# Two-layer transformer trunk with several attention types and feed-forward blocks

A Trainium2 kernel in Tile, and a series of changes to it. Each change is traced through the code, then its result is given.

The kernel runs an even layer (latent and differential attention), an odd layer and feed-forward blocks over 512 rows of width 1024. Weights stream from HBM through `Weights`, which splits each block into a high and a low F32R part held in a five-slot pool. Attention is software-pipelined by `skewed`: units pass through score, transpose and value stages and, in differential attention, a normalise stage, with projections as fillers between them. TensorE writes eight PSUM banks shared out by tag, VectorE and ScalarE read them, and GpSimd computes the reciprocal root-mean-squares. Order comes from tracked accesses to tiles and slots, and in the even layer's output projection from `tc.manual_schedule`, which keeps four engines in written order.

## The inputs

The reference program's inputs, by name, type and shape:

~~~text
x: float32 [1, 512, 1024]
ev_pre_g: float32 [1, 1024]
ev_w_in: float32 [1, 1024, 1952]
ev_cq_g: float32 [1, 256]
ev_w_uq: float32 [1, 256, 768]
ev_ckv_g: float32 [1, 128]
ev_w_ukv: float32 [1, 128, 1024]
ev_lam_q1: float32 [1, 64]
ev_lam_k1: float32 [1, 64]
ev_lam_q2: float32 [1, 64]
ev_lam_k2: float32 [1, 64]
ev_subln_g: float32 [1, 128]
ev_w_out: float32 [1, 1024, 1024]
ev_post_g: float32 [1, 1024]
od_pre_g: float32 [1, 1024]
od_w_in: float32 [1, 1024, 3072]
od_w_out: float32 [1, 512, 1024]
od_post_g: float32 [1, 1024]
ffn_pre_g: float32 [2, 1024]
ffn_w_up: float32 [2, 1024, 5632]
ffn_conv_w: float32 [2, 3, 5632]
ffn_conv_b: float32 [2, 5632]
ffn_w_down: float32 [2, 2816, 1024]
ffn_post_g: float32 [2, 1024]
~~~

## The kernel

This version passes the check below. Parts that the changes do not touch are left out, as marked.

~~~python
import math
from contextlib import ExitStack
import numpy as np
import concourse.bass as bass
import concourse.tile as tile
from concourse import mybir
F32 = mybir.dt.float32
F32R = mybir.dt.float32r
BF16 = mybir.dt.bfloat16
AF = mybir.ActivationFunctionType
ALU = mybir.AluOpType
PSUM = bass.MemoryType.PSUM
SYNC = mybir.DependencyInfo(mybir.DependencyClass.Sync, mybir.DependencyReason.DATA)
P = 128
S = 512
D = 1024
NT = S // P
KD = D // P
EPS = 1e-6
BIG = 1e30
FF = 2816
NF = FF // P
HF = NF // 2
LAM_INIT = 0.8 - 0.6 * math.exp(0.0)
WARM = 16
TURN = 4
ORDER = (3, 2, 1, 0)
LATER = (0, 1, 2, 3, 4, 5, 6, 7, 10, 8, 9)
PAIRED = [f for k in range(HF) for f in (k, HF + k)]
TAIL = 4
class Weights:
# ... lines 32 to 35 left out
    def load(self):
        src, w = self.units[len(self.raws)]
        raw = self.raw_pool.tile([P, 1024], F32, tag="wraw", name="wraw", bufs=3)
        self.nc.sync.dma_start(raw[:, :w], src)
        self.raws.append(raw)
    def _emit(self):
        n = len(self.made)
        if callable(self.units[n]):
            self.raws.append(None)
            self.made.append(self.units[n]())
            return
        if len(self.raws) == n:
# ... lines 48 to 51 left out
        self.split(h, l, raw, w)
        self.made.append((h, l))
    def pair(self):
        return (self.pool.tile([P, 1024], F32R, tag="wh", name="wh"),
                self.pool.tile([P, 1024], F32R, tag="wl", name="wl"))
# ... lines 57 to 59 left out
    def ahead(self, n):
        while len(self.made) < min(len(self.units), n):
            self._emit()
    def next(self):
        self.ahead(self.pos + self.depth)
        r = self.made[self.pos]
        self.made[self.pos] = None
        self.pos += 1
        return r
def trunk(tc, A, out):
    nc = tc.nc
    PE, ACT, DVE, POOL = nc.tensor, nc.scalar, nc.vector, nc.gpsimd
    with ExitStack() as top:
        cst = top.enter_context(tc.tile_pool(name="cst", bufs=1))
        glob = top.enter_context(tc.tile_pool(name="glob", bufs=1))
        wpool = top.enter_context(tc.tile_pool(name="wpool", bufs=5))
        chp = top.enter_context(tc.tile_pool(name="chp", bufs=2))
        gap = top.enter_context(tc.tile_pool(name="gap", bufs=1))
        GAP = 32
        def spacer(pool, w):
            POOL.memset(pool.tile([P, w], F32, tag="spacer", name="spacer", bufs=1)[:, 0:1], 0.0)
        pp = top.enter_context(tc.tile_pool(name="pp", bufs=1, space=PSUM))
        BANKS = {"a": 3, "s": 2, "t": 1, "o": 1, "n": 1}
        def bank(tag, name, *shape):
            t = pp.tile([P, S], F32, tag=tag, name=name, bufs=BANKS[tag])
            if not shape:
                return t[:]
            n = math.prod(shape)
            names = "abc"[:len(shape)]
            return t[:, :n].rearrange(f"p ({' '.join(names)}) -> p {' '.join(names)}",
                                      **dict(zip(names, shape)))
        dpool = top.enter_context(tc.tile_pool(name="dram", bufs=1, space=bass.MemoryType.DRAM))
        tc_dram = [dpool.tile([S, D], F32, tag=f"spill{n}", name=f"spill{n}") for n in range(2)]
        X = [glob.tile([P, D], F32, tag=f"X{i}", name=f"X{i}") for i in range(NT)]
        lead = cst.tile([P, 80], F32, tag="lead", name="lead")
        POOL.memset(lead[:, 0:1], 0.0)
        ident = cst.tile([P, P], F32, tag="ident", name="ident")
        epst = cst.tile([P, 4], F32, tag="epst", name="epst")
        mhalf = cst.tile([P, 4], F32, tag="mhalf", name="mhalf")
        spacer(gap, GAP)
        def load_x(i):
            nc.sync.dma_start(X[i][:], A["x"][i * P:(i + 1) * P, :])
        load_x(3)
        zero = chp.tile([P, P], F32, tag="s", name="zero")
# ... lines 104 to 130 left out
        W = Weights(nc, wpool, units, 5)
        def gain(name, row):
            g = glob.tile([P, D], F32, tag="gain", name="gain", bufs=2)
# ... lines 134 to 138 left out
        def rstd(ms, more=None):
            n = ms.shape[1]
            v = chp.tile([P, 4], F32, tag="rv", name="rv", bufs=4)
            r = chp.tile([P, 4], F32, tag="rr", name="rr", bufs=4)
            POOL.tensor_tensor(v[:, :n], ms, epst[:, :n], ALU.add)
            if more is not None:
                POOL.tensor_tensor(v[:, :n], v[:, :n], more, ALU.add)
            POOL.tensor_tensor(r[:, :n], v[:, :n], mhalf[:, :n], ALU.pow)
            return r
        def mean_square(src):
            w = src.shape[1]
            junk = chp.tile([P, D], BF16, tag="junk", name="junk", bufs=1)
            ms = chp.tile([P, 1], F32, tag="ms", name="ms", bufs=4)
            ACT.activation(junk[:, :w], src, AF.Square, scale=w ** -0.5, accum_out=ms[:])
            return rstd(ms[:])
        def new_xnT():
            return (glob.tile([P, KD, S], F32R, tag="xh", name="xh"),
                    glob.tile([P, KD, S], F32R, tag="xl", name="xl"))
        def normalise(i, g, xnT, tags, xn=None):
            r = mean_square(X[i][:])
            if xn is None:
                xn = chp.tile([P, D], F32, tag="s", name="xn")
# ... lines 161 to 163 left out
        def turned(i, xnT, tags, xn):
            def turn():
                for n, k0 in enumerate((0, 4)):
                    tp = bank(tags[n], "tp", 4, P)
                    for k in range(4):
                        PE.transpose(tp[:, k], xn[:, (k0 + k) * P:(k0 + k + 1) * P], ident[:])
                    d = (slice(None), slice(k0, k0 + 4), slice(i * P, (i + 1) * P))
                    split(xnT[0][d], xnT[1][d], tp)
            return turn
        def part_of(t, ms, n, a, g, between=None, dve_first=False):
# ... lines 174 to 178 left out
            def product():
                DVE.tensor_tensor(o, a, g[:, c], ALU.mult)
            if dve_first:
                product()
            junk = chp.tile([P, D], BF16, tag="junk", name="junk", bufs=1)
# ... lines 184 to 188 left out
        def begin(pool=None, tag="s"):
            return ((pool or chp).tile([P, D], F32, tag=tag, name="t", **({"bufs": 2} if tag in ("z", "sp") else {})),
                    begin_sum())
        def begin_sum():
            return chp.tile([P, 2], F32, tag="ms", name="ms2", bufs=4)
# ... lines 194 to 212 left out
        def skewed(units, fillers=(), every=1):
            depth = max(len(u) for u in units)
            state = [None] * len(units)
            fillers = list(fillers)
            for step in range(len(units) + depth - 1):
                if fillers and step % every == every - 1:
                    fillers.pop(0)()
                for d in range(depth):
                    n = step - d
                    if 0 <= n < len(units) and d < len(units[n]):
                        state[n] = units[n][d](state[n])
            for f in fillers:
                f()
# ... lines 226 to 230 left out
        def down_weights(layer, sp, g_tile, t2):
# ... lines 232 to 234 left out
            def sub(o, a, b):
                DVE.tensor_tensor(o, a, b, ALU.subtract)
            def add(o, a, b):
                DVE.tensor_tensor(o, a, b, ALU.add)
            def raw(pool, tag, k, c=slice(0, 2 * S)):
                r = pool.tile([P, 1024], F32, tag=tag, name="wraw", bufs=3)
                nc.sync.dma_start(r[:, :c.stop - c.start], src[k, :, c])
                return r
            def unit(n):
                if n < 2 * HF:
# ... lines 245 to 254 left out
                    else:
                        b = held.pop(k)
                        if k == 3:
                            t = glob.tile([P, KD, S], F32, tag="xh", name="t2")
# ... lines 259 to 277 left out
        def ffn(layer, xnT, pending, final):
            with ExitStack() as es:
                fp = es.enter_context(tc.tile_pool(name=f"fp{layer}", bufs=1, reuse_waits="tile"))
                sp = es.enter_context(tc.tile_pool(name=f"fs{layer}", bufs=3, reuse_waits="tile"))
                cw = fp.tile([P, NF, 2, 4], F32, tag="cw", name="cw")
                nc.sync.dma_start(cw[:], A["ffn_conv"][layer])
                g_tile = lambda: (fp.tile([P, 1024], F32R, tag="gh", name="gh", bufs=HF),
                                  fp.tile([P, 1024], F32R, tag="gl", name="gl", bufs=HF))
# ... lines 286 to 303 left out
                def home(key):
                    if key not in homes:
                        pool, tag = {"X": (glob, key), "g": (glob, "gain"), "s": (chp, "s"), "x": (glob, "xl")}[key[0]]
                        if key == "xl":
                            homes[key] = pool.tile([P, KD, S], F32, tag=tag, name="hold")[:].rearrange("p a b -> p (a b)")
                            t2.update({j: homes[key][:, 1024 + j * S:1024 + (j + 1) * S] for j in range(3)})
                        else:
                            homes[key] = pool.tile([P, 1024], F32, tag=tag, name="hold", bufs=2 if key[0] in "gs" else 1)
# ... lines 312 to 320 left out
                for n, f in enumerate(PAIRED):
                    y = sp.tile([P, 2, S], F32, tag="y", name="y")
# ... lines 323 to 390 left out
                uu = sp.tile([P, 2, S], F32, tag="y", name="uu")
# ... lines 392 to 395 left out
                PLAN = {"a": (lambda s: 3 - 2 * s, 0, 0), "b": (lambda s: 5 - s, 0, 1), "c": (lambda s: 2 - 2 * s, 1, 0)}
# ... lines 397 to 400 left out
                for n in range(HF - TAIL):
# ... lines 402 to 407 left out
                    if n == 2:
                        g_post = gain("ffn_post_g", layer)
                        if not final:
                            g_next = gain("od_pre_g", 0)
                    if n == 4:
                        for z in range(2):
                            early_q.append(begin(sp, "y"))
                            part_of(*early_q[z], 1, uu[:, z], g_post)
                    if n == 5:
                        for i in ORDER:
                            X[i] = glob.tile([P, D], F32, tag=f"X{i}", name=f"X{i}")
                            nc.sync.dma_start(X[i][:], spill[i * P:(i + 1) * P, :])
                while len(later) < HF:
                    split_later()
                ws = [[W.next(), W.next()] for _ in range(TAIL)]
                nx = None if final else new_xnT()
                turns = []
                if final:
                    with tc.manual_schedule(engines={DVE.engine, ACT.engine, POOL.engine}):
                        for s in range(2):
                            def bank_done(m):
# ... lines 429 to 431 left out
                            i, j = 3 - 2 * s, 2 - 2 * s
                            t, ms = begin()
                            part_of(t, ms, 0, bank_done("a"), g_post)
                            part_of(t, ms, 1, (uu[:, s], bank_done("b")), g_post)
                            r = rstd(ms[:, 0:1], ms[:, 1:2])
                            if s == 0:
                                store(i, t, r, out)
                            tq, mq = early_q[s]
                            part_of(tq, mq, 0, (uu[:, s], bank_done("c")), g_post,
                                    (lambda: store(i, t, r, out)) if s else None)
                            store(j, tq, rstd(mq[:, 1:2], mq[:, 0:1]), out)
                    return None, []
                def close(i, cs, at=None):
                    turns.append(normalise(i, g_next, nx, "tn", residual(i, cs, g_post, None, at)))
                for s in range(2):
                    for m in "abc":
# ... lines 448 to 456 left out
        def even():
            with ExitStack() as es:
                ap = es.enter_context(tc.tile_pool(name="ea", bufs=1, reuse_waits="tile"))
                dqk = [ap.tile([P, 2, S], F32, tag=f"dqk{h}", name=f"dqk{h}") for h in range(4)]
                dq, dk = [t[:, 0] for t in dqk], [t[:, 1] for t in dqk]
                dv = ap.tile([P, NT, 512], F32, tag="dv", name="dv")
                oM = (ap.tile([P, 4, S], F32R, tag="omh", name="omh"),
                      ap.tile([P, 4, S], F32R, tag="oml", name="oml"))
# ... lines 465 to 471 left out
                def softmax_negated(sc, ps, table, n, bufs, reads=None):
                    s = sc.tile([P, S], F32, tag="s", name="s", bufs=bufs)
                    st = sc.tile([P, 2], F32, tag="st", name="st", bufs=6)
                    m = DVE.tensor_tensor_reduce(out=s[:, :n], in0=ps, in1=table, scale=1.0, scalar=3e38,
                                                 op0=ALU.add, op1=ALU.min, accum_out=st[:, 0:1])
                    if reads is not None:
                        reads.append(m.ins.name)
                    ACT.activation(s[:, :n], s[:, :n], AF.Exp, bias=st[:, 0:1], scale=-1.0,
                                   accum_out=st[:, 1:2])
                    return s, st
                def transposed(sc, s, nb, on_act, tag, bufs=3):
                    tp = bank(tag, "tpp", 4, P)
                    for j in range(nb):
                        PE.transpose(tp[:, j], s[:, j * P:(j + 1) * P], ident[:])
                    pt = sc.tile([P, 4, P], F32, tag="pt", name="pt", bufs=bufs)
                    if on_act:
# ... lines 488 to 491 left out
                with ExitStack() as e1:
                    mp = e1.enter_context(tc.tile_pool(name="em", bufs=1, reuse_waits="tile"))
                    mq = [mp.tile([P, S], F32, tag=f"mq{h}", name=f"mq{h}") for h in range(8)]
                    mk = [mp.tile([P, S], F32, tag=f"mk{h}", name=f"mk{h}") for h in range(8)]
                    mv = mp.tile([P, NT, 512], F32, tag="mv", name="mv")
# ... lines 497 to 499 left out
                    def diff_qk(h, z):
                        acc = bank("a", "aqk")
                        wh, wl = W.next()
                        for k in range(KD):
                            mm3(acc, wh[:, k * P:(k + 1) * P], wl[:, k * P:(k + 1) * P],
                                xh[:, k], xl[:, k], k == 0, k == KD - 1)
                        if z == 0:
                            ACT.activation(dq[h], acc, AF.Copy, scale=-0.125)
                        else:
                            DVE.tensor_copy(dk[h], acc)
                    with ExitStack() as e2:
                        cp = e2.enter_context(tc.tile_pool(name="ec", bufs=1, reuse_waits="tile"))
                        cgain = cp.tile([P, 384], F32, tag="cgain", name="cgain")
                        rtab = cp.tile([P, NT, 2, 32], F32, tag="rtab", name="rtab")
                        qtab = cp.tile([P, 2, S], F32, tag="qtab", name="qtab")
                        cT = (cp.tile([P, 3, S], F32R, tag="cth", name="cth"),
                              cp.tile([P, 3, S], F32R, tag="ctl", name="ctl"))
                        wc = [W.next() for _ in range(4)]
                        nc.sync.dma_start(cgain[:, :256], A["ev_cq_g"][0:1, :].partition_broadcast(P))
                        nc.sync.dma_start(cgain[:, 256:], A["ev_ckv_g"][0:1, :].partition_broadcast(P))
                        nc.sync.dma_start(rtab[:], A["rope_tok"])
                        nc.sync.dma_start(qtab[:], A["rope_q"])
                        for i in ORDER:
# ... lines 523 to 530 left out
                            ctok = cp.tile([P, 4, P], F32, tag="ctok", name="ctok", bufs=2)
                            cf = ctok[:].rearrange("p a b -> p (a b)")
                            ra = cp.tile([P, 2, 32], F32, tag="ra", name="ra", bufs=2)
# ... lines 534 to 536 left out
                            DVE.tensor_tensor(ctok[:, 3].rearrange("p (a b) -> p a b", a=4),
                                              ra[:, 0:1].to_broadcast([P, 4, 32]),
                                              ra[:, 1:2].to_broadcast([P, 4, 32]), ALU.add)
                            DVE.scalar_tensor_tensor(cf[:, 0:256], a[:, 0:256], rq[:, 0:1], cgain[:, 0:256],
                                                     ALU.mult, ALU.mult)
# ... lines 542 to 544 left out
                            for k in range(4):
                                PE.transpose(tp[:, k], ctok[:, k], ident[:])
                            split(cT[0][:, :, t], cT[1][:, :, t], tp[:, 0:3])
                            ACT.copy(mk[0][64:128, t], tp[64:128, 3])
# ... lines 549 to 576 left out
                    sc = e1.enter_context(tc.tile_pool(name="esc", bufs=1, reuse_waits="tile"))
                    mmask = sc.tile([P, S], F32, tag="mmask", name="mmask")
                    nc.scalar.dma_start(mmask[:], A["mla_mask"])
                    def score(p2, i, z):
                        def f(_):
                            h, w = 2 * p2 + z, (i + 1) * P
                            s_ps = bank("s", "sps")
                            PE.matmul(s_ps[:, :w], mq[h][:, i * P:(i + 1) * P], mk[h][:, :w], start=True, stop=True)
                            s, st = softmax_negated(sc, s_ps[:, :w], mmask[:, 384 - i * P:], w, 3)
                            rd = sc.tile([P, 1], F32, tag="rd", name="rd", bufs=4)
                            DVE.reciprocal(rd[:], st[:, 1:2])
                            DVE.tensor_scalar(s[:, :w], s[:, :w], rd[:, 0:1], None, ALU.mult)
                            return s
                        return f
                    pts = {}
                    off = (0, 512, 896, 1152, 1280)
                    def turn(p2, i, z):
                        def f(s):
                            if i == 0:
                                pts[p2, z] = sc.tile([P, 1280], F32, tag="pt", name="pt", bufs=3)
                            pt = pts[p2, z]
                            tp = bank("tn"[z], "tpp", 4, P)
                            for j in range(i + 1):
                                PE.transpose(tp[:, j], s[:, j * P:(j + 1) * P], ident[:])
                            for j in range(0, i + 1, 2):
                                n = min(2, i + 1 - j)
                                c = off[j] + (i - j) * P
                                d = off[j + 1] - off[j] - P
                                o = pt[:, c:c + P] if n == 1 else pt[:, c:c + 2 * d].rearrange(
                                    "p (a b) -> p a b", a=2)[:, :, 0:P]
                                t = tp[:, j] if n == 1 else tp[:, j:j + 2]
                                if z:
                                    ACT.copy(o, t)
                                else:
                                    DVE.tensor_copy(o, t)
                        return f
                    def value(p2, i, z):
                        def f(_):
                            if i < NT - 1 or z == 0:
                                return
                            o = bank("o", "o")
                            for j in range(NT):
                                for y in range(2):
                                    h = 2 * p2 + y
                                    PE.matmul(o[y * 64:(y + 1) * 64, j * P:], mv[:, j, h * 64:(h + 1) * 64],
                                              pts[p2, y][:, off[j]:off[j + 1]], start=(j == 0), stop=(j == NT - 1))
                            split(oM[0][:, p2], oM[1][:, p2], o)
                        return f
                    wv = []
                    def diff_v(i):
                        if not wv:
                            wv.extend(W.next() for _ in range(4))
                        t = slice(i * P, (i + 1) * P)
                        a = bank("a", "av")
# ... lines 631 to 636 left out
                        else:
                            ACT.copy(dv[:, i], a)
                    skewed([[g(p2, i, z) for g in (score, turn, value)]
                            for p2 in range(4) for i in range(NT) for z in range(2)],
                           [lambda i=i: diff_v(i) for i in range(NT)], 100)
                sc = es.enter_context(tc.tile_pool(name="esd", bufs=1, reuse_waits="tile"))
                oD = (sc.tile([P, 4, S], F32R, tag="odh", name="odh"),
                      sc.tile([P, 4, S], F32R, tag="odl", name="odl"))
                subg = sc.tile([P, P], F32, tag="subg", name="subg")
                nc.scalar.dma_start(subg[:], A["ev_subln_g"][0:1, :].partition_broadcast(P))
                lamb = sc.tile([P, 4, 64], F32, tag="lamb", name="lamb")
                nc.scalar.dma_start(lamb[:], A["ev_lam"].partition_broadcast(P))
                reads = []
                neglam = sc.tile([P, 1], F32, tag="neglam", name="neglam")
                alibi = sc.tile([P, 4, S], F32, tag="alibi", name="alibi")
                nc.scalar.dma_start(alibi[:], A["alibi"])
                lj = sc.tile([P, 64], F32, tag="lj", name="lj")
                ls = sc.tile([P, 2], F32, tag="ls", name="ls")
                for z in range(2):
                    DVE.tensor_tensor_reduce(out=lj[:], in0=lamb[:, 2 * z], in1=lamb[:, 2 * z + 1], scale=1.0,
                                             scalar=0.0, op0=ALU.mult, op1=ALU.add, accum_out=ls[:, z:z + 1])
                le = sc.tile([P, 2], F32, tag="le", name="le")
                ACT.activation(le[:], ls[:], AF.Exp)
                ld = sc.tile([P, 1], F32, tag="ld", name="ld")
                DVE.tensor_tensor(ld[:], le[:, 1:2], le[:, 0:1], ALU.subtract)
                DVE.tensor_scalar(neglam[:], ld[:], -LAM_INIT, None, ALU.add)
                DVE.tensor_scalar(subg[:], subg[:], 1.0 - LAM_INIT, None, ALU.mult)
                g_post, g_next = gain("ev_post_g", 0), gain("ffn_pre_g", 0)
                wx = es.enter_context(tc.tile_pool(name="ewx", bufs=2, reuse_waits="tile"))
# ... lines 666 to 668 left out
                def pair():
                    if len(W2.made) < 2:
                        return make()
                    return [ap.tile([P, D], F32R, tag=f"dqk{n}", name="wo") for n in range(2)]
                W2.pair = pair
                wout = [W2.next() for _ in range(2)]
                nx = new_xnT()
                otoks, dens = {}, {}
                def score(h, i):
                    def f(_):
                        w = (i + 1) * P
                        if i == ORDER[0]:
                            otoks[h] = sc.tile([P, NT, P], F32, tag="otok", name="otok2", bufs=2)
                            dens[h] = sc.tile([P, 6, NT], F32, tag="den", name="den", bufs=2)
                        s_ps = [bank("s", "sps") for _ in range(2)]
                        with tc.high_priority():
                            for z in range(2):
                                r = slice(z * 64, (z + 1) * 64)
                                m = PE.matmul(s_ps[z][:, :w], dq[h][r, i * P:(i + 1) * P], dk[h][r, :w],
                                              start=True, stop=True)
                                if z:
                                    tc.keep_in_program_order(m)
                                else:
                                    for n in reads:
                                        tc.add_manual_dep(m.ins, n, SYNC, reason="both banks")
                        reads.clear()
                        (s2, st2), (s1, st1) = [softmax_negated(sc, s_ps[z][:, :w], alibi[:, h, 384 - i * P:], w, 5, reads)
                                                for z in (1, 0)]
                        v = dens[h][:, :, i:i + 1]
                        DVE.reciprocal(v[:, 0], st2[:, 1:2])
                        DVE.scalar_tensor_tensor(v[:, 1], v[:, 0], st1[:, 1:2], neglam[:], ALU.mult, ALU.mult)
                        DVE.scalar_tensor_tensor(s1[:, :w], s2[:, :w], v[:, 1], s1[:, :w], ALU.mult, ALU.add)
                        DVE.reciprocal(v[:, 2], st1[:, 1:2])
                        return s1
                    return f
                def turn(h, i):
                    return lambda s: transposed(sc, s, i + 1, i % 2, "t")
                def value(h, i):
                    def f(pt):
                        o = bank("o", "o", P)
                        for j in range(i + 1):
                            PE.matmul(o[:], pt[:, j], dv[:, j, h * P:(h + 1) * P], start=(j == 0), stop=(j == i))
                        v, otok = dens[h][:, :, i:i + 1], otoks[h]
                        DVE.tensor_scalar(otok[:, i], o[:], v[:, 2], None, ALU.mult)
                        jk = sc.tile([P, P], BF16, tag="jk", name="jk")
                        ACT.activation(jk[:], otok[:, i], AF.Square, scale=P ** -0.5, accum_out=v[:, 3])
                        return rstd(v[:, 3])
                    return f
                def norm(h, i):
                    def f(r):
                        o = otoks[h][:, i]
                        DVE.scalar_tensor_tensor(o, o, r[:, 0:1], subg[:], ALU.mult, ALU.mult)
                    return f
                def finish(h):
                    def f(_):
                        tp = bank("t", "tpo", NT, P)
                        for i in range(NT):
                            PE.transpose(tp[:, i], otoks[h][:, i], ident[:])
                        split(oD[0][:, h], oD[1][:, h], tp.rearrange("p a b -> p (a b)"))
                    return f
                def normed(i, r, t):
                    for c in (slice(0, S), slice(S, D)):
                        DVE.scalar_tensor_tensor(t[:, c], X[i][:, c], r[:, 0:1], g_next[:, c], ALU.mult, ALU.mult)
                BANK = {3: "aa", 2: "an", 1: "ss", 0: "aa"}
                accs = {}
                def project(i, half, part):
                    q = slice(i * P, (i + 1) * P)
                    if i not in accs:
                        accs[i] = [bank(tag, "ao") for tag in BANK[i]]
                    o = (oM, oD)[part]
                    while len(wout) < 4 * part + 4:
                        wout.append(W.next())
                    terms = [(o[0][:, k, q], o[1][:, k, q], *wout[4 * part + k]) for k in range(4)]
                    row_product(accs[i], terms, part == 0, part == 1, (half,))
                units = []
                for h in range(4):
                    for i in ORDER:
                        st = [score(h, i), turn(h, i), value(h, i), norm(h, i)]
                        if i == ORDER[-1]:
                            st.append(finish(h))
                        units.append(st)
                fillers = [lambda h=h, z=z: diff_qk(h, z) for h in range(1, 4) for z in range(2)]
                last = fillers.pop()
                fillers.append(lambda: (last(), wout.append(W2.next())))
                early = [(i, half) for i in (3, 2) for half in range(2)]
                fillers += [lambda i=i, half=half: project(i, half, 0) for i, half in early]
                skewed(units, fillers, 2)
                wout.extend(W.next() for _ in range(4))
                norms, turns = [], []
                with tc.manual_schedule(engines={PE.engine, DVE.engine, ACT.engine, POOL.engine}):
                    for n, i in enumerate(ORDER):
                        t, ms = begin() if n < 2 else (ap.tile([P, D], F32, tag=f"dqk{n}", name="t"), begin_sum())
                        for half in range(2):
                            for part in range(2):
                                if part or (i, half) not in early:
                                    project(i, half, part)
                            if half == 0:
                                part_of(t, ms, 0, accs[i][0], g_post, dve_first=True)
                                if n > 1:
                                    turns.pop(0)()
                                if n:
                                    j, tj = norms.pop()
                                    rj = mean_square(X[j][:])
                        part_of(t, ms, 1, accs[i][1], g_post)
                        r = rstd(ms[:, 0:1], ms[:, 1:2])
                        if n:
                            normed(j, rj, tj)
                        DVE.scalar_tensor_tensor(X[i][:], t[:], r[:, 0:1], X[i][:], ALU.mult, ALU.add)
                        norms.append((i, t))
                        turns.append(turned(i, nx, "to" if n < 2 else "na", t))
                    r = mean_square(X[i][:])
                def turn_next():
# ... lines 781 to 783 left out
        def odd(xnT, pending):
            xh, xl = xnT
            with ExitStack() as es:
                ap = es.enter_context(tc.tile_pool(name="oa", bufs=1, reuse_waits="tile"))
                cq = [ap.tile([P, S], F32, tag=f"cq{u}", name=f"cq{u}") for u in range(6)]
                ck = [ap.tile([P, S], F32, tag=f"ck{u}", name=f"ck{u}") for u in range(6)]
                cv = ap.tile([P, NT, 256], F32, tag="cv", name="cv")
                cv12 = ap.tile([P, 4, 512], F32, tag="cv12", name="cv12")
                tab12 = ap.tile([P, 2, 4, P], F32, tag="tab12", name="tab12")
                nc.scalar.dma_start(tab12[:], A["dil_tab12"])
                oS = (ap.tile([P, 2, S], F32R, tag="osh", name="osh"),
                      ap.tile([P, 2, S], F32R, tag="osl", name="osl"))
                ob = ap.tile([P, 4, 4, 66], F32, tag="ob", name="ob")
                on = ap.tile([P, NT, 4, 66], F32, tag="on", name="on")
                sb = es.enter_context(tc.tile_pool(name="sb", bufs=1, reuse_waits="tile"))
                sq, sk = [[t[:, u] for u in range(2)] for t in (sb.tile([P, 2, S], F32, tag="sq", name="sq"),
                                                                sb.tile([P, 2, S], F32, tag="sk", name="sk"))]
                sv = sb.tile([P, NT, 256], F32, tag="sv", name="sv")
                smask = sb.tile([P, S], F32, tag="smask", name="smask")
                tri = sb.tile([P, 2, P], F32R, tag="tri", name="tri")
                trif = sb.tile([P, 2, P], F32, tag="z", name="trif", bufs=2)
                nc.scalar.dma_start(smask[:], A["sb_mask"])
                nc.scalar.dma_start(trif[:], A["sb_tri"])
                DVE.tensor_copy(tri[:], trif[:])
                def proj_T(dst, scale, permuted, on_act):
                    acc = bank("a", "apt")
                    wh, wl = W.next()
                    for k in range(KD):
                        mm3(acc[:], wh[:, k * P:(k + 1) * P], wl[:, k * P:(k + 1) * P],
# ... lines 813 to 817 left out
                    if on_act:
                        ACT.activation(d, src, AF.Copy, scale=scale)
                    else:
                        DVE.tensor_scalar(d, src, scale, None, ALU.mult)
                def proj_V(dst):
                    ws = [W.next() for _ in range(2)]
                    def tile_V(i):
                        t = slice(i * P, (i + 1) * P)
# ... lines 826 to 836 left out
                for i in ORDER:
# ... lines 838 to 845 left out
                    st = sb.tile([P, 512], F32, tag="sp", name="vst", bufs=2)
# ... lines 847 to 857 left out
                def sb_scores(u):
                    zs = [sb.tile([P, 1280], F32, tag="z", name="z", bufs=2) for _ in range(2)]
# ... lines 860 to 871 left out
                    for z in zs:
                        sp = sb.tile([P, 1280], F32, tag="sp", name="sp", bufs=2)
# ... lines 874 to 880 left out
                def sb_weights(z, sp):
                    sh = sb.tile([P, 1280], F32R, tag="sh", name="sh")
                    sl = sb.tile([P, 1280], F32R, tag="sl", name="sl")
# ... lines 884 to 918 left out
                def score12(hp, rp):
                    def f(_):
                        zp = [bank("s", "z12", 2, 2, P) for _ in range(2)]
                        s = sb.tile([P, 2, 2, 2, P], F32, tag="z", name="s12", bufs=2)
                        nm = sb.tile([P, 2, 2], F32, tag="nm12", name="nm12", bufs=2)
                        for rr in range(2):
                            r = 2 * rp + rr
                            c = slice(r * P, (r + 1) * P)
                            for g in range(2):
                                u = 2 * (g + 1) + hp
                                for y in range(2):
                                    rw = slice(y * 64, y * 64 + 64)
                                    PE.matmul(zp[y][:, rr, g], cq[u][rw, c], ck[u][rw, c], start=True, stop=True)
                        for y in range(2):
                            h = 2 * hp + y
                            for rr in range(2):
                                r = 2 * rp + rr
                                for g in range(2):
                                    DVE.tensor_tensor_reduce(
                                        out=s[:, y, rr, g], in0=zp[y][:, rr, g], in1=tab12[:, g, h], scale=1.0,
                                        scalar=(3e38 if g == 0 else nm[:, y, rr:rr + 1]), op0=ALU.add, op1=ALU.min,
                                        accum_out=(nm[:, y, rr:rr + 1] if g == 0 else ob[:, r, h, 65:66]))
                                ACT.activation(s[:, y, rr], s[:, y, rr], AF.Exp, bias=ob[:, r, h, 65:66], scale=-1.0,
                                               accum_out=ob[:, r, h, 64:65])
                        return s
                    return f
                def turn12(hp, rp):
                    def f(s):
                        pt = sb.tile([P, 2, 2, 2, P], F32, tag="sp", name="pt12", bufs=2)
                        for y in range(2):
                            tp = bank("tn"[y], "t12", 2, 2, P)
                            for rr in range(2):
                                for g in range(2):
                                    PE.transpose(tp[:, rr, g], s[:, y, rr, g], ident[:])
                            if y:
                                ACT.copy(pt[:, y], tp)
                            else:
                                DVE.tensor_copy(pt[:, y], tp)
                        return pt
                    return f
                def value12(hp, rp):
                    def f(pt):
                        if rp == 0:
                            o12[hp] = bank("o", "o12", 2, 4, 64)
                        for y in range(2):
                            for rr in range(2):
                                r = 2 * rp + rr
                                for g in range(2):
                                    c = g * 256 + (2 * hp + y) * 64
                                    PE.matmul(o12[hp][:, y, r], pt[:, y, rr, g], cv12[:, r, c:c + 64],
                                              start=(g == 0), stop=(g == 1))
                        if rp:
                            for y in range(2):
                                DVE.tensor_copy(ob[:, :, 2 * hp + y, 0:64], o12[hp][:, y])
# ... lines 973 to 980 left out
                oG = [[ap.tile([P, S], F32R, tag=f"cq{2 + 2 * n + k}", name="og") for k in range(2)] for n in range(2)]
                st0 = ap.tile([P, 2, NT, 4], F32, tag="st0", name="st0")
                wt = ap.tile([P, 2, NT, 4], F32, tag="wt", name="wt")
                tab0 = sb.tile([P, 4, 256], F32, tag="sh", name="tab0")
                nc.sync.dma_start(tab0[:], A["dil_tab0"])
                span0 = {i: (max(0, i - 1), (i + 1 - max(0, i - 1)) * P) for i in range(NT)}
                def score0(i):
                    def f(_):
                        j0, w = span0[i]
                        z = [bank("s", "z0", 2, 256) for _ in range(2)]
                        s = sb.tile([P, 4, 256], F32, tag="z", name="s0", bufs=2)
                        for u in range(2):
                            for hh in range(2):
                                rw = slice(hh * 64, hh * 64 + 64)
                                PE.matmul(z[hh][:, u, :w], cq[u][rw, i * P:(i + 1) * P],
                                          ck[u][rw, j0 * P:(i + 1) * P], start=True, stop=True)
                        for u in range(2):
                            for hh in range(2):
                                h = 2 * u + hh
                                nm = st0[:, 1, i, h:h + 1]
                                DVE.tensor_tensor_reduce(out=s[:, h, :w], in0=z[hh][:, u, :w],
                                                         in1=tab0[:, h, 256 - w:], scale=1.0, scalar=3e38,
                                                         op0=ALU.add, op1=ALU.min, accum_out=nm)
                                ACT.activation(s[:, h, :w], s[:, h, :w], AF.Exp, bias=nm, scale=-1.0,
                                               accum_out=st0[:, 0, i, h:h + 1])
                        return s
                    return f
                def turn0(i):
                    def f(s):
                        w = span0[i][1]
                        pt = sb.tile([P, 4, 256], F32, tag="sp", name="pt0", bufs=2)
                        for u in range(2):
                            tp = bank("tn"[u], "t0", 2, 256)
                            for hh in range(2):
                                for b in range(0, w, P):
                                    PE.transpose(tp[:, hh, b:b + P], s[:, 2 * u + hh, b:b + P], ident[:])
                            (DVE.tensor_copy if u else ACT.copy)(pt[:, 2 * u:2 * u + 2, :w], tp[:, :, :w])
                        mn = sb.tile([P, 4], F32, tag="mn", name="mn", bufs=2)
                        dn = sb.tile([P, 2, 4], F32, tag="dn", name="dn", bufs=2)
                        dens, nms = (st0[:, 0, i], on[:, i, :, 64]), (st0[:, 1, i], on[:, i, :, 65])
                        DVE.tensor_tensor(mn[:], nms[0], nms[1], ALU.min)
                        for n in range(2):
                            DVE.tensor_tensor(wt[:, n, i], mn[:], nms[n], ALU.subtract)
                        ACT.activation(wt[:, :, i], wt[:, :, i], AF.Exp)
                        for n in range(2):
                            DVE.tensor_tensor(dn[:, n], wt[:, n, i], dens[n], ALU.mult)
                        DVE.tensor_tensor(dn[:, 0], dn[:, 0], dn[:, 1], ALU.add)
                        DVE.reciprocal(dn[:, 0], dn[:, 0])
                        DVE.tensor_tensor(wt[:, :, i], wt[:, :, i], dn[:, 0:1].to_broadcast([P, 2, 4]), ALU.mult)
                        return pt
                    return f
                def value0(i):
                    def f(pt):
                        j0, w = span0[i]
                        nb = w // P
                        o = bank("o", "o0", 4, 64)
                        for h in range(4):
                            for b in range(nb):
                                PE.matmul(o[:, h], pt[:, h, b * P:(b + 1) * P], cv[:, j0 + b, h * 64:(h + 1) * 64],
                                          start=(b == 0), stop=(b == nb - 1))
                        m = [ap.tile([P, 4, 64], F32, tag=f"ck{2 + 2 * n + i % 2}", name=f"m{n}") for n in range(2)]
                        for n in range(2):
                            DVE.tensor_tensor(m[n][:], on[:, i, :, 0:64] if n else o,
                                              wt[:, n, i].unsqueeze(2).to_broadcast([P, 4, 64]), ALU.mult)
                        DVE.tensor_tensor(m[0][:], m[0][:], m[1][:], ALU.add)
                        return m[0][:].rearrange("p a b -> p (a b)")
                    return f
                def merged(i):
                    def f(m):
                        tp = bank("t", "tpo", 2, P)
                        for k in range(2):
                            PE.transpose(tp[:, k], m[:, k * P:(k + 1) * P], ident[:])
                        q = slice(i * P, (i + 1) * P)
                        for k in range(2):
                            split(oG[0][k][:, q], oG[1][k][:, q], tp[:, k])
# ... lines 1056 to 1058 left out
                W2.pair = lambda: [pool.tile([P, D], F32R, tag=tag, name="wo") for pool, tag in homes.pop(0)]
# ... lines 1060 to 1174 left out
def kernel(**inputs):
# ... lines 1176 to 1179 left out
    A = {n: nc.dram_tensor(f"in_{n}", v.shape, mybir.dt.from_np(v.dtype), kind="ExternalInput").ap()
         for n, v in arrays.items()}
    out = nc.dram_tensor("out_0_dram", (S, D), F32, kind="ExternalOutput").ap()
# ... lines 1183 to 1187 left out
~~~

## The check

Each version is built for the chip and then run in the instruction-level simulator with its race detector on. The run must end, and the outputs must be finite and agree with the reference within bounds. A version can fail by a data race (a PSUM bank conflict among them), a semaphore race, a deadlock, NaN or inf, wrong values, a read of memory that it has not written, or a refusal by the build. The simulator fills memory that was never written with NaN and refuses most reads of bytes that still belong to an earlier tile. Tile gives a tile its slot at its first write; tiles of one tag take their slots in the order in which the code first writes them, while other ready work may be reordered; a deadlock over slots is found when the kernel is built.

## Change 1, to the kernel above

~~~diff
--- before.py
+++ after.py
@@ -10,7 +10,6 @@
 AF = mybir.ActivationFunctionType
 ALU = mybir.AluOpType
 PSUM = bass.MemoryType.PSUM
-SYNC = mybir.DependencyInfo(mybir.DependencyClass.Sync, mybir.DependencyReason.DATA)
 P = 128
 S = 512
 D = 1024
@@ -469,13 +468,11 @@
                     load_x(i)
                 xnT = new_xnT()
                 xh, xl = xnT
-                def softmax_negated(sc, ps, table, n, bufs, reads=None):
+                def softmax_negated(sc, ps, table, n, bufs):
                     s = sc.tile([P, S], F32, tag="s", name="s", bufs=bufs)
                     st = sc.tile([P, 2], F32, tag="st", name="st", bufs=6)
-                    m = DVE.tensor_tensor_reduce(out=s[:, :n], in0=ps, in1=table, scale=1.0, scalar=3e38,
-                                                 op0=ALU.add, op1=ALU.min, accum_out=st[:, 0:1])
-                    if reads is not None:
-                        reads.append(m.ins.name)
+                    DVE.tensor_tensor_reduce(out=s[:, :n], in0=ps, in1=table, scale=1.0, scalar=3e38,
+                                             op0=ALU.add, op1=ALU.min, accum_out=st[:, 0:1])
                     ACT.activation(s[:, :n], s[:, :n], AF.Exp, bias=st[:, 0:1], scale=-1.0,
                                    accum_out=st[:, 1:2])
                     return s, st
@@ -640,13 +637,10 @@
                             for p2 in range(4) for i in range(NT) for z in range(2)],
                            [lambda i=i: diff_v(i) for i in range(NT)], 100)
                 sc = es.enter_context(tc.tile_pool(name="esd", bufs=1, reuse_waits="tile"))
-                oD = (sc.tile([P, 4, S], F32R, tag="odh", name="odh"),
-                      sc.tile([P, 4, S], F32R, tag="odl", name="odl"))
                 subg = sc.tile([P, P], F32, tag="subg", name="subg")
                 nc.scalar.dma_start(subg[:], A["ev_subln_g"][0:1, :].partition_broadcast(P))
                 lamb = sc.tile([P, 4, 64], F32, tag="lamb", name="lamb")
                 nc.scalar.dma_start(lamb[:], A["ev_lam"].partition_broadcast(P))
-                reads = []
                 neglam = sc.tile([P, 1], F32, tag="neglam", name="neglam")
                 alibi = sc.tile([P, 4, S], F32, tag="alibi", name="alibi")
                 nc.scalar.dma_start(alibi[:], A["alibi"])
@@ -673,6 +667,8 @@
                 W2.pair = pair
                 wout = [W2.next() for _ in range(2)]
                 nx = new_xnT()
+                oD = (sc.tile([P, 4, S], F32R, tag="odh", name="odh"),
+                      sc.tile([P, 4, S], F32R, tag="odl", name="odl"))
                 otoks, dens = {}, {}
                 def score(h, i):
                     def f(_):
@@ -681,18 +677,10 @@
                             otoks[h] = sc.tile([P, NT, P], F32, tag="otok", name="otok2", bufs=2)
                             dens[h] = sc.tile([P, 6, NT], F32, tag="den", name="den", bufs=2)
                         s_ps = [bank("s", "sps") for _ in range(2)]
-                        with tc.high_priority():
-                            for z in range(2):
-                                r = slice(z * 64, (z + 1) * 64)
-                                m = PE.matmul(s_ps[z][:, :w], dq[h][r, i * P:(i + 1) * P], dk[h][r, :w],
-                                              start=True, stop=True)
-                                if z:
-                                    tc.keep_in_program_order(m)
-                                else:
-                                    for n in reads:
-                                        tc.add_manual_dep(m.ins, n, SYNC, reason="both banks")
-                        reads.clear()
-                        (s2, st2), (s1, st1) = [softmax_negated(sc, s_ps[z][:, :w], alibi[:, h, 384 - i * P:], w, 5, reads)
+                        for z in range(2):
+                            r = slice(z * 64, (z + 1) * 64)
+                            PE.matmul(s_ps[z][:, :w], dq[h][r, i * P:(i + 1) * P], dk[h][r, :w], start=True, stop=True)
+                        (s2, st2), (s1, st1) = [softmax_negated(sc, s_ps[z][:, :w], alibi[:, h, 384 - i * P:], w, 5)
                                                 for z in (1, 0)]
                         v = dens[h][:, :, i:i + 1]
                         DVE.reciprocal(v[:, 0], st2[:, 1:2])
@@ -712,12 +700,8 @@
                         DVE.tensor_scalar(otok[:, i], o[:], v[:, 2], None, ALU.mult)
                         jk = sc.tile([P, P], BF16, tag="jk", name="jk")
                         ACT.activation(jk[:], otok[:, i], AF.Square, scale=P ** -0.5, accum_out=v[:, 3])
-                        return rstd(v[:, 3])
-                    return f
-                def norm(h, i):
-                    def f(r):
-                        o = otoks[h][:, i]
-                        DVE.scalar_tensor_tensor(o, o, r[:, 0:1], subg[:], ALU.mult, ALU.mult)
+                        r = rstd(v[:, 3])
+                        DVE.scalar_tensor_tensor(otok[:, i], otok[:, i], r[:, 0:1], subg[:], ALU.mult, ALU.mult)
                     return f
                 def finish(h):
                     def f(_):
@@ -743,7 +727,7 @@
                 units = []
                 for h in range(4):
                     for i in ORDER:
-                        st = [score(h, i), turn(h, i), value(h, i), norm(h, i)]
+                        st = [score(h, i), turn(h, i), value(h, i)]
                         if i == ORDER[-1]:
                             st.append(finish(h))
                         units.append(st)
~~~

The change folds `norm` into `value`, drops the priority, program-order and manual-dependency calls around the `score` matmuls, and moves the `oD` allocation below `new_xnT()`. Two things are to be checked: whether each `score` matmul still waits for the earlier `softmax_negated` read of its `s` bank, and whether `finish`, now one step earlier, transposes `otoks[h]` only after all its rows are scaled.

`BANKS` gives tag "s" two banks, and each `score` takes both. The two matmuls contract partitions 0–63 and 64–127 but write different banks; by the PSUM page of the Trainium skill, different row tiles are not able to access the same PSUM bank at the same time. Each bank is read by the `tensor_tensor_reduce` in `softmax_negated`. A later tile of the tag gets a held slot only when the accessors of the tile that holds it are done, so the next unit's matmul waits for that read. The removed `SYNC` edges made its first matmul wait for both reads; the priority and order calls steered scheduling. The place holds.

`value` now writes `otok[:, i]` on DVE, squares it on ACT, gets `r` from POOL and scales in place on DVE, each linked by tracked accesses. For head `h` these run at steps 4h + 2 to 4h + 5, and `finish` at 4h + 6. Its transposes read the scaled tile. `otoks[h + 2]` first needs one of the two `otok` slots at step 4h + 10, after that `finish`.

`oD` is first written by `split` in `finish`, so its moved `tile` calls claim slots at the same point.

Verdict: it passes the check.

Result: the version passed the check.

## Change 2, on top of change 1

~~~diff
--- before.py
+++ after.py
@@ -741,7 +741,7 @@
                 norms, turns = [], []
                 with tc.manual_schedule(engines={PE.engine, DVE.engine, ACT.engine, POOL.engine}):
                     for n, i in enumerate(ORDER):
-                        t, ms = begin() if n < 2 else (ap.tile([P, D], F32, tag=f"dqk{n}", name="t"), begin_sum())
+                        t, ms = ap.tile([P, D], F32, tag=f"dqk{n}", name="t"), begin_sum()
                         for half in range(2):
                             for part in range(2):
                                 if part or (i, half) not in early:
~~~

The change takes `t` for all four row tiles from `ap` under tags `dqk0` to `dqk3`, where the first two came from `begin()`. Two things are to be checked: whether each `t` keeps its slot until its `turned` transposes have read it, and whether every `project` read of the `wo` pair in `dqk0` and `dqk1` can finish before `t` is first written there.

`turns.pop(0)()` runs at `n` = 2 and 3, and transposes the first two `t` tiles. A slot is released only after every accessor of its tile, those transposes included. Each `t` keeps its slot.

The third pair that `W2` makes lies in `dqk0` and `dqk1`, one slot each, and is `wout[2]`. `project(i, half, 0)` reads it for k = 2. Rows 3 and 2 are done as fillers, but rows 1 and 0 read it inside `tc.manual_schedule`, where PE, DVE, ACT and POOL keep written order. At `n` = 0 the DVE `product` in `part_of` first writes `t` in `dqk0`, so it waits for all those reads.

At `n` = 2, PE passes `project(1, 0, 0)` and then meets the transposes of row 3, with `project(1, 1, 0)` behind them. They read `t` after `normed`, a DVE instruction behind the blocked `product`. So `product` waits for `wo`, `wo` for PE, PE for `normed`, and `normed` for `product`. The five `wh` slots, held by `wout[3]` to `wout[7]`, stay full too, so the prefetched splits wait as well. The build deadlocks.

Verdict: it deadlocks.

Result: the version deadlocked.

~~~text
DeadlockException: Deadlock detected!
Tile wh_2225 (needed by I-2227, InstTensorCopy from kernel.py::57) is waiting for a slot of tag 'wh' (without tag= or offset=, a tile's tag is its name) of pool 'wpool' (bufs=5); all of that tag's slots are held by wh_1612, wh_1719, wh_1817, wh_1924, wh_2029.
Tile wraw_2241 (needed by I-2242, InstDMACopy from kernel.py::38) is waiting for a slot of tag 'wraw' (without tag= or offset=, a tile's tag is its name) of pool 'wpool' (bufs=3); all of that tag's slots are held by wraw_2223, wraw_2229, wraw_2235.
Tile t_2249 (needed by I-2263, InstTensorTensor from kernel.py::179) is waiting for a slot of tag 'dqk0' of pool 'ea' (bufs=1); all of that tag's slots are held by wo_1955.
If the tiles on a line above must be live at the same time, raise bufs= for their tag or give some of them another tag.
[cut]
~~~

## Change 3, on top of change 1

~~~diff
--- before.py
+++ after.py
@@ -737,7 +737,6 @@
                 early = [(i, half) for i in (3, 2) for half in range(2)]
                 fillers += [lambda i=i, half=half: project(i, half, 0) for i, half in early]
                 skewed(units, fillers, 2)
-                wout.extend(W.next() for _ in range(4))
                 norms, turns = [], []
                 with tc.manual_schedule(engines={PE.engine, DVE.engine, ACT.engine, POOL.engine}):
                     for n, i in enumerate(ORDER):
~~~

The change removes the `wout.extend` call after `skewed`, so that the loop in `project` fetches the last four pairs inside `manual_schedule`. Two things are to be checked: whether `wout[4 * part + k]` names the same weights in the same order, and whether splits emitted there by `W.next` can get `wh` and `wl` slots without waiting on work ordered behind them.

The early fillers call `project` with part 0, which fills `wout` to four entries. The first call with part 1 is `project(3, 0, 1)` at `n` = 0, since `(3, 0)` is in `early`. Its loop takes four consecutive pairs from `W`, the same four in the same order. The naming holds.

`W` has depth 5 and `wpool` five slots. Handing out `wout[3]` has already made four pairs beyond it, so `wout[3]` to `wout[7]` fill tag `wh`. The next `W.next` emits a sixth split, now inside `tc.manual_schedule`. TensorE has no SBUF write port (PSUM page of the Trainium skill), so the split runs on DVE, ACT or POOL, all kept in written order. It waits for `wout[3]`, last read by `project(0, 1, 0)` at `n` = 3.

Before that, at `n` = 2, PE must transpose row 3, which needs `normed` on DVE, fed by `mean_square` on ACT and `rstd` on POOL. All three are written after the split, so whichever engine holds it blocks `normed`. Split waits for PE, PE for `normed`, `normed` for the split. Unsplit `wraw` tiles fill their three slots as well. The build deadlocks.

Verdict: it deadlocks.

Result: the version deadlocked.

~~~text
DeadlockException: Deadlock detected!
Tile wh_2229 (needed by I-2231, InstTensorCopy from kernel.py::57) is waiting for a slot of tag 'wh' (without tag= or offset=, a tile's tag is its name) of pool 'wpool' (bufs=5); all of that tag's slots are held by wh_1612, wh_1719, wh_1817, wh_1924, wh_2029.
Tile wraw_2245 (needed by I-2246, InstDMACopy from kernel.py::38) is waiting for a slot of tag 'wraw' (without tag= or offset=, a tile's tag is its name) of pool 'wpool' (bufs=3); all of that tag's slots are held by wraw_2227, wraw_2233, wraw_2239.
If the tiles on a line above must be live at the same time, raise bufs= for their tag or give some of them another tag.
  line 1166, in kernel: with tile.TileContext(nc) as tc:
~~~
